# A change to a kernel

A Trainium2 kernel in raw Bass. Each change is traced through the code before it is run; then its result is given, and at the end why.

## The inputs

From the reference program:

~~~python
D_MODEL = 1024
BATCH = 1
SEQ = 1024
DEPTH = 2
GRID_W = 64
CTX_LEN = 256
N_MIXERS = 2
MIXER_MLA = 0
MIXER_CONV = 1
N_A = (DEPTH + 1) // 2
N_B = DEPTH // 2
MLA_HEADS = 8
Q_LORA = 384
KV_LORA = 128
NOPE_DIM = 128
ROPE_DIM = 64
V_DIM = 128
QK_DIM = NOPE_DIM + ROPE_DIM
ROPE_THETA = 10000.0
Q_BLOCK = 128
CONV_WIDTH = 31
FFN_DIM = 2816
FFN_CONV_WIDTH = 3
EPS = 1e-6
kernel_name = "hybrid_mla_conformer_dit_block"
_drawn_inputs = setup_inputs
def setup_inputs(seed: int = 0) -> dict:
    key = jax.random.key(seed)
    ks = iter(jax.random.split(key, 40))
    f32 = jnp.float32
    D = D_MODEL
    def nrm(shape, scale):
        return jax.random.normal(next(ks), shape, f32) * scale
    def gain(shape):
        return 1.0 + nrm(shape, 0.05)
    return {
        "x": nrm((BATCH, SEQ, D), 1.0),
        "c": nrm((BATCH, D), 1.0),
        "ctx": nrm((BATCH, CTX_LEN, D), 1.0),
        "c_ctx": nrm((D,), 1.0),
        "w_mod": nrm((DEPTH, D, 6 * D), 0.5 * D ** -0.5),
        "b_mod": nrm((DEPTH, 6 * D), 0.01),
        "g_pre_mix": gain((DEPTH, D)),
        "g_post_mix": gain((DEPTH, D)),
        "g_pre_ffn": gain((DEPTH, D)),
        "g_post_ffn": gain((DEPTH, D)),
        "mla_w_dqkv": nrm((N_A, D, Q_LORA + KV_LORA + ROPE_DIM), D ** -0.5),
        "mla_g_q": gain((N_A, Q_LORA)),
        "mla_w_uq": nrm((N_A, Q_LORA, MLA_HEADS * QK_DIM), Q_LORA ** -0.5),
        "mla_g_kv": gain((N_A, KV_LORA)),
        "mla_w_ukv": nrm((N_A, KV_LORA, MLA_HEADS * (NOPE_DIM + V_DIM)), KV_LORA ** -0.5),
        "mla_w_o": nrm((N_A, MLA_HEADS * V_DIM, D), (MLA_HEADS * V_DIM) ** -0.5),
        "cv_w_pw1": nrm((N_B, D, 2 * D), D ** -0.5),
        "cv_b_pw1": nrm((N_B, 2 * D), 0.01),
        "cv_w_dw": nrm((N_B, CONV_WIDTH, D), CONV_WIDTH ** -0.5),
        "cv_b_dw": nrm((N_B, D), 0.01),
        "cv_g_ln": gain((N_B, D)),
        "cv_b_ln": nrm((N_B, D), 0.01),
        "cv_w_pw2": nrm((N_B, D, D), D ** -0.5),
        "cv_b_pw2": nrm((N_B, D), 0.01),
        "ffn_w_up": nrm((DEPTH, D, 2 * FFN_DIM), D ** -0.5),
        "ffn_w_dw": nrm((DEPTH, FFN_CONV_WIDTH, 2 * FFN_DIM), FFN_CONV_WIDTH ** -0.5),
        "ffn_b_dw": nrm((DEPTH, 2 * FFN_DIM), 0.01),
        "ffn_w_down": nrm((DEPTH, FFN_DIM, D), FFN_DIM ** -0.5),
    }
def setup_inputs(seed=0):
    import zlib
    import numpy as np
    out = dict(_drawn_inputs(seed))
    spreads = {}
    factors = {'g_pre_mix': 3.317,
     'g_post_mix': 2.821,
     'g_post_ffn': 2.79,
     'mla_g_q': 8.0,
     'mla_g_kv': 3.296,
     'cv_b_pw1': 30.586,
     'cv_b_dw': 22.934,
     'cv_g_ln': 3.549,
     'cv_b_ln': 38.613,
     'cv_b_pw2': 28.891,
     'ffn_b_dw': 8.0}
    for name, (base, spread) in spreads.items():
        noise = np.random.default_rng([zlib.crc32(name.encode()), seed]).standard_normal(out[name].shape)
        drawn = base * np.exp(spread * noise) if base else spread * noise
        out[name] = jnp.asarray(drawn.astype(out[name].dtype))
    for name, factor in factors.items():
        out[name] = (out[name] * factor).astype(out[name].dtype)
    return out
~~~

## The kernel

This version passes the check below. Parts that the changes do not touch are left out, as marked.

~~~python
import math
from contextlib import ExitStack
import concourse.bass as bass
from concourse import mybir
P = 128
D = 1024
L = 1024
CTX = 256
KEYS = L + CTX
CB = D // P
HALF = 512
HEADS = 8
ROPE = 64
GRID_W = 64
NKB = KEYS // P
# ... lines 16 to 22 left out
U_DQKV, U_HEAD, U_WO = 0, 5, 13
# ... lines 24 to 43 left out
PE_TAPS, PE_TAPS_LAST = 10, HALF_TAPS - 1
F_A, F_T, F_RT, F_ACCX, F_RAW, F_SQ, F_ACC, F_MD, F_END = 0, 8192, 10240, 11520, 11776, 13824, 15872, 16896, 19968
F_LATSQ = 5632
R_H, R_W, R_G = 19968, 36352, 44544
R_MOD0, R_KRW = 44544, 50688
R_CQ, R_K0, R_V0, R_V1, R_K1, R_PT, R_CKV, R_KR, R_Q = 19968, 26112, 28672, 31232, 33792, 40448, 44544, 47104, 49664
SPARE = 52736
REGIONS = (("low", 0, 15872), ("set", 15872, 19968), ("acts", 19968, 36352), ("weights", 36352, 44544), ("high", 44544, 53760))
T_1, T_2, T_3 = 15872, 44544, 48640
RING, ACC_Y, ACC_X, DIAG = 8192, 10240, 10752, 11264
X_RES, X_RES_LATE = (15872, 44544), 0
SIG, CONV_SUM, TAP_DIAGS, CONV_U, CONV_ACC = 8192, 10240, 15872, 28160, 31360
NEXT_H = (44544, 19968)
S_1, S_6, S_5, S_7, U_G, U_V, MAIN_T, SUMS = 0, 512, 1024, 1536, 2048, 3072, 4096, 6144
FIRST_T, FIRST_SUMS = 8192, (10240, 10752, 11264, SPARE)
PRODUCTS = (("gate", 0, "a"), ("s2", 1, "b"), ("s1", 2, "c"), ("s3", 3, "b"), ("gate", 4, "a"), ("s4", 5, "c"), ("val", 6, "b"))
BANKS = ({"a": 5, "c": 6, "b": 7}, {"a": 1, "c": 2, "b": 3})
def slot_of(u):
    return u if u < U_HEAD else (u - U_HEAD) % 2 if u < U_WO else (u - U_WO) % 4
# ... lines 63 to 87 left out
    at, count = {}, [0] * 4
# ... lines 89 to 93 left out
    for kind, n, slot in order:
        count[slot] += 1
        at[kind, n] = slot, 16 * count[slot]
    return at
LAND = landings()
def dn_landing(layer, d):
    s, before = d % 8, layer * (17 if d % 8 < 4 else 16)
# ... lines 101 to 124 left out
    for n, (b, half, c, k) in enumerate(order):
# ... lines 126 to 140 left out
    for n, (kind, what) in list(freed.items()):
        if kind == "add_next":
            freed[n] = freed[index[(*what, 1)]]
    before = {key: max([n + 1 for n, s in enumerate(stats[:stats.index(key)]) if s[2] == key[2]], default=0) for key in stats}
    return index, freed, sums, before
SQ_INDEX, SQ_FREED, SQ_SUMS, STAT_BEFORE = squares()
# ... lines 147 to 149 left out
        self.engine, self.sem, self.n, self.term = engine, sem, 0, 0
# ... lines 151 to 163 left out
def build(nc, xT, ctxT, units, modw, vecs, ident_d, fold_d, cs_d, outT):
    F32, F32R = mybir.dt.float32, mybir.dt.float32r
    ALU, ACT, AX = mybir.AluOpType, mybir.ActivationFunctionType, mybir.AxisListType
    MUL, ADD, SUB = ALU.mult, ALU.add, ALU.subtract
    xs_d = nc.dram_tensor("residual", (CB, P, L), F32, kind="Internal").ap()
    os_d = nc.dram_tensor("heads_out", (HEADS, P, L), F32, kind="Internal").ap()
    g_d = nc.dram_tensor("gated", (FB, P, L), F32, kind="Internal").ap()
    with ExitStack() as ctx:
        F, R = {}, {}
        for name, at, end in REGIONS:
            if at:
                with nc.sbuf_tensor(f"{name}_f32r", [P, end - at], F32R) as R[at]:
# ... lines 176 to 178 left out
        S = ctx.enter_context(nc.sbuf_tensor("small", [P, NC_SMALL], F32))
        ones = ctx.enter_context(nc.sbuf_tensor("ones", [P, P], F32))
        ident = ctx.enter_context(nc.sbuf_tensor("ident", [P, P], F32))
        PS = ctx.enter_context(nc.psum_tensor("psum", [P, 8 * HALF], F32))
        def sem(name):
            return ctx.enter_context(nc.semaphore(name))
        small_in, ctx_in, table_in = sem("small_in"), sem("ctx_in"), sem("table_in")
        x_in = [sem(f"x_in{s}") for s in range(CB // 2)]
        raw_in = [sem(f"raw_in{s}") for s in range(4)]
        dn_in = [sem(f"dn_in{s}") for s in range(8)]
        w_hi, w_lo = sem("w_hi"), sem("w_lo")
        mm_done, mm_free = sem("mm_done"), sem("mm_free")
        const_set = sem("const_set")
        sq_ready, sq_used = sem("sq_ready"), sem("sq_used")
        dq_in = [sem(f"dq_in{u}") for u in range(U_HEAD)]
        sums_out, std_ready, diag_ready, rt_out = sem("sums_out"), sem("std_ready"), sem("diag_ready"), sem("rt_out")
        rows_done, row_out, cols_out = sem("rows_done"), sem("row_out"), sem("cols_out")
        ctx_sq, ctx_added, kv_sq, shift_out, h_used, kr_turned, kr_folded = (
            sem("ctx_sq"), sem("ctx_added"), sem("kv_sq"), sem("shift_out"), sem("h_used"), sem("kr_turned"), sem("kr_folded"))
        silu_c = sem("silu_c")
        scale_in = [sem(f"scale_in{j}") for j in range(CB // 2)]
        shift_in = [sem(f"shift_in{k}") for k in range(CB)]
        mod_in = [sem(f"mod_in{s}") for s in range(2)]
        mod_acc, mod_mm, mod_out = sem("mod_acc"), sem("mod_mm"), sem("mod_out")
        ht_ready, h_act, h_hi, h_lo = sem("ht_ready"), sem("h_act"), sem("h_hi"), sem("h_lo")
        latent_in, mmx_done, lat_scaled, lat_hi, lat_lo = (
            sem("latent_in"), sem("mmx_done"), sem("lat_scaled"), sem("lat_hi"), sem("lat_lo"))
        pj_done, pj_free, pj_t, pj_hi, fold_done = sem("pj_done"), sem("pj_free"), sem("pj_t"), sem("pj_hi"), sem("fold_done")
        s_done, s_max, s_free, p_ready = sem("s_done"), sem("s_max"), sem("s_free"), sem("p_ready")
        tp_done, tp_hi, tp_lo, pt_free, o_free = sem("tp_done"), sem("tp_hi"), sem("tp_lo"), sem("pt_free"), sem("o_free")
        o_stored = [sem(f"o_stored{s}") for s in range(2)]
        blk_in = [sem(f"blk_in{k}") for k in range(CB)]
        y_out, sq_new, sq_added, sq_one = sem("y_out"), sem("sq_new"), sem("sq_added"), sem("sq_one")
        stat_sums, stat_std, stat_diag, stat_rt = sem("stat_sums"), sem("stat_std"), sem("stat_diag"), sem("stat_rt")
        y_scaled, x_new, x_pool, x_out, t_new, t_hi, t_lo, t_act, centred, mean_out, sq_pair = (
            sem("y_scaled"), sem("x_new"), sem("x_pool"), sem("x_out"), sem("t_new"), sem("t_hi"), sem("t_lo"), sem("t_act"), sem("centred"), sem("mean_out"), sem("sq_pair"))
        b_new, b_pool, b_hi, b_lo = sem("b_new"), sem("b_pool"), sem("b_hi"), sem("b_lo")
        s_new, s1_out, u_new, c22_new, c_new = sem("s_new"), sem("s1_out"), sem("u_new"), sem("c22_new"), sem("c_new")
        tap_mid, tap_g, tap_v, silu_g, g_new, g_out, g_hi, g_lo = (
# ... lines 218 to 223 stand in the diff
            return next(start for _, start, end in REGIONS if start <= at and at + n <= end)
        def f(at, n=L):
            start = region(at, n)
            return F[start][:, at - start:at - start + n]
        def r(at, n=L):
            start = region(at, n)
            return R[start][:, at - start:at - start + n]
        def A(k):
            return f(F_A + k * L)
        def h(k, part, half=None):
            at = R_H + part * CB * L + k * L
            return r(at) if half is None else r(at + half * HALF, HALF)
# ... lines 236 to 241 left out
        def raw(s):
            return f(F_RAW + s * L)
        def dq_raw(u):
            return f(F_RAW + u * L if u < 2 else F_MD + (u - 2) * L)
        def w(slot, part, at=0, n=L):
            base = R_W + slot * 2 * L if not isinstance(slot, int) or slot < 4 else R_KRW
            return r(base + part * L + at, n)
# ... lines 249 to 254 left out
        def bank(b, n=HALF, at=0):
            return PS[:, b * HALF + at:b * HALF + at + n]
        RT_POST, RT_PRE, STAT = bank(1), bank(7), 3
        RT, RTX, RTKV = PS[:, 4 * HALF:6 * HALF], bank(6, CTX), PS[:, 2 * HALF:2 * HALF + KEYS]
        CQ, CKV, KRT = [f(F_A + k * L) for k in range(3)], f(3072, KEYS), f(4352, KEYS)
# ... lines 260 to 268 left out
        ODD_SUM = bank(2)
        def scale_w(k, n=1):
            return f(R_H + k * L, n * L)
        def shift_w(k):
            return f(R_MOD0 + k * L)
        def mod_acc_at(t):
            return f(SPARE) if t % 3 == 1 else f(F_MD + 2 * L)
        def conv_out(i):
            return bank(4 + i % 2)
        def tap(t, i):
            return V[:, V_WDW + t * CB + i:V_WDW + t * CB + i + 1]
        def tap_sum(j, i):
            return S[:, C_WS + j * CB + i:C_WS + j * CB + i + 1] if j < HALF_TAPS - 1 else tap(TAPS - 1, i)
# ... lines 282 to 291 left out
        def half_unit(slot):
            return [[r(R_W + slot * L + part * HALF + k * P, P) for part in range(2)] for k in range(CB // 2)]
# ... lines 294 to 318 left out
            return A_half(k, 0) if b % 2 and half else f(X_RES[b % 2] + k * HALF, HALF)
        FOLD = f(F_ACCX, P)
        CS, ROPET, OST = f(F_SQ), [f(F_SQ + L + i * HALF, HALF) for i in range(2)], [f(F_ACC + i * HALF, HALF) for i in range(2)]
# ... lines 322 to 328 stand in the diff
            if not isinstance(value, int) or value > 0:
# ... lines 330 to 342 stand in the diff
        def head_of(par, i):
            c = (par + 1) // 2
            return (2 * i + c, c)
        def half_steps(step):
            step(0, 0, 0, turned=False, weighed=False)
            step(1, 1, 0, weighed=False)
# ... lines 349 to 351 left out
            step(16, 4, 3, scored=False)
            step(17, 5, 3, scored=False, turned=False)
        block = ctx.enter_context(nc.Block())
        @block.sync
        def _(sp):
            sp.dma_start(V[:, :], vecs).then_inc(small_in, 16)
# ... lines 358 to 360 left out
            for u in range(2):
                sp.dma_start(dq_raw(u), units[u]).then_inc(dq_in[u], 16)
# ... lines 363 to 365 left out
            for k in range(CB):
                sp.dma_start(shift_w(k), modw[0, k]).then_inc(shift_in[k], 16)
            sp.dma_start(f(F_T, CB * CTX).rearrange("p (k n) -> p k n", k=CB), ctxT.rearrange("k p n -> p k n")).then_inc(ctx_in, 16)
            for u in range(2, U_HEAD):
                sp.dma_start(dq_raw(u), units[u]).then_inc(dq_in[u], 16)
            def load_unit(kind, n, u):
                slot = LAND[kind, n][0]
                sp.dma_start(raw(slot), units[u]).then_inc(raw_in[slot], 16)
            def load_units(first, last):
                for u in range(first, last):
                    wait(sp, w_lo, u - 1)
                    load_unit("unit", u, u)
            def load_up(layer, v):
                if v >= 4:
                    j, val = divmod(v - 4, 2)
                    sp.wait_ge(w_lo, W_FFN[layer] + (v - 3 if j < 3 else 6 + 7 * (j - 3) + 6 + val))
                load_unit(f"up{layer}", v, U_FFN[layer] + v)
            def load_residual(b, half):
                for k in range(CB):
                    src = xT if b == 0 else xs_d
                    sp.dma_start(x_res(b, half, k), src[k][:, half * HALF:(half + 1) * HALF]).then_inc(blk_in[k], 16)
            def store_x(b, half, k):
                if b == 3 and half and k % 2:
                    sp.wait_ge(x_pool, k // 2 + 1)
# ... lines 390 to 397 left out
            def load_down(layer, turn, j, gated):
# ... lines 399 to 411 left out
                if gated:
                    half = turn // 2
                    sp.wait_ge(g_out, 16 * (FB * layer + j + 1))
# ... lines 415 to 417 left out
                sp.dma_start(f(F_RAW + at, HALF), src).then_inc(dn_in[s], 16)
# ... lines 419 to 426 left out
            def ffn(layer, b):
# ... lines 428 to 440 left out
                for turn in range(4):
                    for j in range(FB):
# ... lines 443 to 449 left out
                        if turn == 1 and j == 4:
                            sp.wait_ge(mm_done, op_done(layer, MAIN - 1, 6))
                            sp.wait_ge(x_out, 16 * 16 * b)
# ... lines 453 to 457 left out
                        if turn == 3 and j == 15:
                            if b == 1:
                                sp.wait_ge(t_lo, T_BASE[1, 0] + CB)
# ... lines 461 to 470 stand in the diff
            sp.wait_ge(mod_mm, 11)
            sp.wait_ge(h_hi, 3 * CB)
            load_residual(0, 0)
            load_units(U_WO + 6, U_WO + 8)
            for v in range(2, 4):
                sp.wait_ge(w_lo, W_WO + 5 + v)
# ... lines 477 to 479 left out
            for q in range(4):
                sp.wait_ge(w_lo, W_FFN[0] + 139 + 3 * FB + 2 * q + 16)
# ... lines 482 to 484 left out
            for q in range(4, 2 * CB):
                sp.wait_ge(w_lo, W_PW1 + q - 3)
                load_unit("pw1", q, U_PW1 + q)
            for n in range(CB):
                sp.wait_ge(w_lo, W_PW1 + 2 * CB + n - 3)
                load_unit("pw2", n, U_PW2 + n)
            sp.wait_ge(conv_done, CB)
            sp.wait_ge(x_out, 16 * 32)
            load_residual(2, 0)
            for v in range(4):
                sp.wait_ge(w_lo, W_PW2 + 5 + v)
# ... lines 496 to 500 left out
            sp.wait_ge(x_out, 16 * 64)
            sp.wait_ge(g_out, 16 * 2 * FB)
        @block.gpsimd
        def _(pool):
# ... lines 505 to 508 left out
            for t in range(10):
                for k in range(2):
                    pool.dma_start(f(F_MD + k * L), modw[t + 2, k]).then_inc(mod_in[k], 16)
                acc = mod_acc_at(t)
                for k in range(CB):
# ... lines 514 to 518 left out
                    else:
                        chain(pool.tensor_scalar(part, part, S[:, C_SC + 2 * k:C_SC + 2 * k + 1], 1.0, MUL, MUL))
                        add = pool.tensor_tensor(acc, acc, part, ADD)
# ... lines 522 to 528 left out
            def add_square(b, half, c, k):
# ... lines 530 to 534 left out
                if k == 1:
                    if STAT_BEFORE[b, half, c]:
                        pool.wait_ge(stat_sums, STAT_BEFORE[b, half, c])
                    first = ring(SQ_INDEX[b, half, c, 0])
                else:
                    pool.wait_ge(sq_added, n_added[0])
                    first = acc
# ... lines 542 to 567 left out
            def ffn(layer, b):
# ... lines 569 to 575 left out
                for k in range(4):
                    pool.tensor_tensor(A_half(4 + k, 0), A_half(4 + k, 0), A_half(4 + k, 1), SUB).then_inc(b_pool, 1)
# ... lines 578 to 608 left out
        def _(act):
            n_h, n_stat, n_square = [0], [0], [0]
            def copy(out, in_, scale=1.0):
                return act.activation(out, in_, ACT.Copy, scale=scale)
            def raw_count(u):
                return 16 * ((u - U_HEAD) // 2 + 1)
            def split(u):
                if u < U_HEAD:
                    act.wait_ge(dq_in[u], 16)
                    src = dq_raw(u)
                else:
                    act.wait_ge(raw_in[(u - U_HEAD) % 2], raw_count(u))
                    src = raw((u - U_HEAD) % 2)
                if u == U_HEAD:
                    act.wait_ge(mm_done, M_DQKV + 1)
                elif u == U_WO + 1:
                    act.wait_ge(pj_done, 10 * HEADS)
                elif u >= U_WO + 2:
                    act.wait_ge(pt_free, 4 + 16 * NKB)
                copy(r(mixer_at(u - U_WO), L) if u >= U_WO else w(slot_of(u), 0), src).then_inc(w_hi, 1)
            def square_full(n, src):
                wait(act, sq_used, n - 2 if n < CB else n - 3)
                act.activation(sq(n), src, ACT.Square).then_inc(sq_ready, 1)
            def std(at, width, n, sums, b=7):
                act.wait_ge(sums_out, sums)
                act.activation(S[:, C_STD:C_STD + n], bank(b, n, at), ACT.Sqrt, scale=1.0 / width,
# ... lines 635 to 639 left out
            act.dma_start(ident[:, :], ident_d).then_inc(small_in, 16)
# ... lines 641 to 646 left out
            for k in range(CB):
                act.wait_ge(x_in[k // 2], 16)
                square_full(k, A(k))
                if k == 3:
                    act.wait_ge(rows_done, 1)
                    copy(ROWS[0:2, 0:HALF], PS[0:2, 0:HALF]).then_inc(row_out, 1)
# ... lines 653 to 655 left out
            copy(ROWS[0:2, 0:HALF], PS[0:2, 0:HALF]).then_inc(row_out, 1)
            act.wait_ge(shift_out, 1)
            for k in range(CB):
                h_parts(A(k), h(k, 0), S[:, C_MOD + k:C_MOD + k + 1])
                if k == 4:
                    act.wait_ge(ctx_in, 16)
                    act.wait_ge(sq_used, CB - 1)
                    act.activation(f(F_SQ, CB * CTX), f(F_T, CB * CTX), ACT.Square).then_inc(ctx_sq, 1)
# ... lines 664 to 668 left out
            def latent(k):
                act.wait_ge(mm_done, M_DQKV + k + 1)
                copy(CQ[k], pair(k)).then_inc(mm_free, 1)
# ... lines 672 to 681 left out
            copy(CKV[:, 0:CTX], bank(6, CTX)).then_inc(latent_in, 1)
            copy(KRT[:, 0:CTX], bank(6, CTX, CTX)).then_inc(latent_in, 1)
            std(N_Q, QLORA_B * P, CB, 3)
            act.wait_ge(mm_done, M_DQKV + 4)
            copy(CKV[:, CTX:], pair(1)).then_inc(mm_free, 1)
# ... lines 687 to 689 left out
            act.activation(f(F_T, KEYS), CKV, ACT.Square).then_inc(kv_sq, 1)
            std(N_KV, P, NKB, 4)
            for k in range(QLORA_B):
                act.wait_ge(lat_scaled, k + 1)
                act.wait_ge(h_used, k + 1)
                copy(r(R_CQ + k * L), CQ[k]).then_inc(lat_hi, 1)
            act.wait_ge(lat_scaled, QLORA_B + 1)
            copy(r(R_CKV, KEYS), CKV).then_inc(lat_hi, 1)
            def piece_hi(head, par, i, first=False):
                kind, start, width = PIECES[i]
                if kind == "qr":
                    act.wait_ge(fold_done, 2 * head + (start // HALF + 1))
                else:
                    act.wait_ge(pj_done, 10 * head + (i + 1))
                src = piece_bank(i, width, first)
                copy(piece_at(kind, par, start, width, 0), src).then_inc(pj_hi, 1)
            def head_unit(head, c, i):
                act.wait_ge(raw_in[(c + 1) % 2], 16 * i + raw_count(U_HEAD + c + 1))
                if isinstance(head, int) and head == 0:
                    act.wait_ge(mm_done, M_DQKV + 2)
# ... lines 710 to 715 stand in the diff
                act.activation(Pt(par, s), PS[:, 0:KEYS], ACT.Exp, bias=S[:, C_NM + c:C_NM + c + 1], scale=SCALE,
                               accum_out=S[:, C_RS + c:C_RS + c + 1]).then_inc(s_free, 1)
            def tp_copy(n, par, kb):
                kbn = NKB * par + kb
# ... lines 720 to 732 stand in the diff
                        heads_back(k)
                    split(U_WO + 1)
                for s in range(4):
                    turns = list(TURNS[s]) if turned else []
                    if turns:
                        tp_copy(n - 1, par - 1, turns.pop(0))
                    if scored:
                        exps(n, par, s)
# ... lines 741 to 753 stand in the diff
                        head_hi(s)
                if isinstance(n, int) and n == 2 * HEADS:
                    for k in (5, 6):
                        heads_back(k)
            def heads_back(k):
                for half in range(2):
                    act.wait_ge(o_stored[half], 16 * k + 32)
                act.dma_start(A(k), os_d[k]).then_inc(blk_in[k], 16)
            def head_hi(k):
                act.wait_ge(blk_in[k], 16)
                copy(h(k, 0), A(k)).then_inc(h_hi, 1)
            piece_hi(0, 0, 0, True)
            act.wait_ge(kr_folded, 1)
            copy(r(R_KR, CTX), bank(5, CTX)).then_inc(lat_hi, 1)
            act.wait_ge(kr_folded, 2)
            copy(r(R_KR + CTX), pair(0)).then_inc(lat_hi, 1)
# ... lines 770 to 784 left out
            def unit_hi(kind, n, at, sem_, free):
                slot, landed = LAND[kind, n]
                act.wait_ge(raw_in[slot], landed)
                act.wait_ge(sem_, free)
                copy(r(at), raw(slot)).then_inc(w_hi, 1)
            def square(src, b, half, c, k, **bias):
# ... lines 791 to 793 left out
                if n >= 4:
                    kind, count = SQ_FREED[n - 4]
                    act.wait_ge({"add": sq_added, "one": sq_one, "pair": sq_pair, "stat": stat_sums}[kind], count)
# ... lines 797 to 860 left out
            def ffn(layer, b):
# ... lines 862 to 888 left out
                def op_hi(p, i):
                    what = PRODUCTS[i][0]
                    if what in ("gate", "val"):
                        slot, landed = LAND[f"up{layer}", 2 * p + 6 + (what == "val")]
# ... lines 893 to 1092 left out
        def _(dve):
            n_norm, n_h, n_diag, n_rt, n_stat = [0], [0], [0], [0], [0]
            chain = Chain(dve, dve_chain)
            def split(u):
                hi, lo = (r(mixer_at(u - U_WO) + part * L) if u >= U_WO else w(slot_of(u), part) for part in range(2))
                dve.wait_ge(w_hi, u + 1)
                src = dq_raw(u) if u < U_HEAD else raw((u - U_HEAD) % 2)
                dve.tensor_tensor(lo, src, hi, SUB).then_inc(w_lo, 1)
            def add_square(n):
                first = n in (1, CB + 1)
# ... lines 1103 to 1162 left out
            dve.tensor_copy(ROWS[0:2, HALF:L], PS[0:2, HALF:L]).then_inc(row_out, 1)
# ... lines 1164 to 1172 left out
            dve.tensor_tensor(f(F_ACCX, CTX), f(F_SQ, CTX), f(F_SQ + CTX, CTX), ADD).then_inc(ctx_added, 1)
# ... lines 1174 to 1194 left out
            dve.scalar_tensor_tensor(out=CKV, in0=CKV, scalar=V[:, V_GKV:V_GKV + 1], in1=RTKV,
                                     op0=MUL, op1=MUL).then_inc(lat_scaled, 1)
            def latent_low(at, n, src, part):
                dve.tensor_tensor(r(at + part, n), src, r(at, n), SUB).then_inc(lat_lo, 1)
# ... lines 1199 to 1203 left out
            latent_low(R_CKV, KEYS, CKV, KEYS)
            dve.wait_ge(table_in, 32)
            dve.wait_ge(mm_done, M_DQKV + 5)
            dve.tensor_tensor(KRT[:, CTX:], pair(0), CS, MUL).then_inc(kr_turned, 1)
            def turn_rotary(head, i):
                kind, start, width = PIECES[i]
# ... lines 1210 to 1228 stand in the diff
                chain(dve.reduce_max(S[:, C_MX + c:C_MX + c + 1], PS[:, 0:KEYS], AX.X))
                dve.tensor_scalar(S[:, C_NM + c:C_NM + c + 1], S[:, C_MX + c:C_MX + c + 1], -SCALE, None, MUL).then_inc(s_max, 1)
            def scales(n, par, s):
# ... lines 1232 to 1235 left out
            def tp_sub(n, par, kb):
                kbn = NKB * par + kb
                dve.wait_ge(tp_hi, NKB * n + (kb + 1))
                at = R_PT + (kbn % 4) * L
                dve.tensor_tensor(r(at + HALF, HALF), bank(3 + kbn % 2), r(at, HALF), SUB).then_inc(tp_lo, 1)
# ... lines 1241 to 1244 left out
            def head_lo(k):
                dve.wait_ge(h_hi, n_h[0] + k + 1)
                dve.tensor_tensor(h(k, 1), A(k), h(k, 0), SUB).then_inc(h_lo, 1)
            def step(n, par, i, scored=True, turned=True, weighed=True):
                for s in range(4):
                    if isinstance(n, int) and n == 2 * HEADS:
                        if s == 0:
                            split(U_WO + 1)
                        else:
                            dve.wait_ge(pt_free, 4 + 15 * NKB)
                            head_lo(s - 1)
                    turns = list(TURNS[s]) if turned else []
                    if scored:
                        maxes(n, par, s)
                        if s == 0 and par == 2:
                            mod_add(3 * i + 2, 3 * CB * i + 2 * CB, CB)
                        if s == 0 and par == 4:
                            mod_add(3 * i + 4, 3 * CB * i + 3 * CB, 2 * CB)
# ... lines 1263 to 1270 stand in the diff
                    if turns:
# ... lines 1272 to 1280 stand in the diff
            turn_rotary(0, 1)
            dve.wait_ge(lat_hi, QLORA_B + 2)
            latent_low(R_KR, CTX, bank(5, CTX), KEYS)
            dve.wait_ge(lat_hi, QLORA_B + 3)
            latent_low(R_KR + CTX, L, pair(0), KEYS)
            dve.wait_ge(lat_lo, QLORA_B + 3)
            for n, q in enumerate((2, 3, 1, 4)):
                piece_lo(0, 0, q, n + 1)
# ... lines 1289 to 1295 left out
            split(U_WO + 2)
            dve.wait_ge(pt_free, 4 + 16 * NKB)
# ... lines 1298 to 1304 left out
            def unit_lo(kind, n, at):
                dve.wait_ge(w_hi, {"up0": W_FFN[0], "pw1": W_PW1, "pw2": W_PW2, "up1": W_FFN[1]}[kind] + n + 1)
                dve.tensor_tensor(r(at + L), raw(LAND[kind, n][0]), r(at), SUB).then_inc(w_lo, 1)
# ... lines 1308 to 1631 left out
        def _(pe):
            n_h, n_diag, n_stat, n_rt, n_mm = [0], [0], [0], [0], [M_WO]
            def three(out, w_parts, x_parts, first, last, continued=False):
                (wh, wl), (xh, xl) = w_parts, x_parts
                pe.matmul(out, wl, xh, start=first, stop=False, skip_group_check=continued)
                pe.matmul(out, wh, xl, start=False, stop=False, skip_group_check=continued)
                return pe.matmul(out, wh, xh, start=False, stop=last, skip_group_check=continued)
# ... lines 1639 to 1728 left out
            pe.wait_ge(w_lo, 5)
# ... lines 1730 to 1742 left out
            for k in range(CB):
                up_block(4, 4, 4, 0, k).then_inc(mm_done if k == CB - 1 else h_used, 1)
                if k == 1:
                    pe.wait_ge(kv_sq, 1)
                    col_sums(F_T, N_KV, True, True, NKB).then_inc(sums_out, 1)
                if k == 4:
                    spread(NKB, b=2)
            def key_fold():
                pe.wait_ge(table_in, 32)
                pe.wait_ge(latent_in, 2)
                pe.wait_ge(lat_scaled, QLORA_B)
                pe.matmul(bank(5, CTX), FOLD[0:ROPE, :], KRT[0:ROPE, 0:CTX], start=True, stop=True).then_inc(kr_folded, 1)
                pe.wait_ge(kr_turned, 1)
# ... lines 1756 to 1762 stand in the diff
                    pe.wait_ge(w_lo, head + (U_HEAD + 1))
                if first and i == 4:
                    pe.wait_ge(pj_free, 1)
                elif not first:
                    pe.wait_ge(pj_free, 10 * head + (i - 1))
# ... lines 1768 to 1778 stand in the diff
                    mm = three(out, [w(slot, p, 6 * P, P) for p in range(2)],
                               [r(R_CKV + p * KEYS + start, width) for p in range(2)], True, True)
                else:
                    for kb in range(QLORA_B):
                        if i == 0 and isinstance(head, int) and head == 0:
                            pe.wait_ge(lat_lo, kb + 1)
# ... lines 1785 to 1791 stand in the diff
                    if i == 1 and isinstance(head, int) and head == 0:
                        pe.wait_ge(table_in, 32)
                    pe.wait_ge(pj_t, 2 * head + (start // HALF + 1))
# ... lines 1795 to 1801 stand in the diff
                    pe.wait_ge(lat_lo, QLORA_B + 3)
                q = (par % 2) * HALF + s * P
                for at, width in KP:
                    three(PS[:, at:at + width], [r(R_Q + p * L + q, P) for p in range(2)],
                          [r(KS[(par // 2) % 2] + p * KEYS + at, width) for p in range(2)], True, False)
                    pe.matmul(PS[:, at:at + width], r(R_Q + 2 * L + q, P), r(R_KR + KEYS + at, width), start=False, stop=False)
                    mm = pe.matmul(PS[:, at:at + width], r(R_Q + 2 * L + q, P), r(R_KR + at, width), start=False, stop=True)
                mm.then_inc(s_done, 1)
            def turn(n, par, kb):
                kbn = NKB * par + kb
                if kb == 0:
                    pe.wait_ge(p_ready, 4 * n + 4)
                pe.wait_ge(tp_lo, NKB * n + (kb + 1))
                for s in range(4):
                    mm = pe.transpose(bank(3 + kbn % 2, P, s * P), Pt(par, s)[:, kb * P:(kb + 1) * P], ident[:, :])
                mm.then_inc(tp_done, 1)
            def weigh(n, par, kb, head):
                kbn = NKB * par + kb
# ... lines 1820 to 1854 stand in the diff
                            weigh(n - back, par - back, kb, 2 * i + (par - back) // 2)
                    if turns:
# ... lines 1857 to 1863 stand in the diff
                        fold(head, p)
            for p in FIRST_ORDER:
                for q in p:
                    piece(0, 0, q, 2 if q == 1 else None, True)
# ... lines 1868 to 1901 left out
            def mixer(b, w0, m0):
                x = halves(0)
                assert n_mm[0] == m0
                if b == 0:
                    for units, blocks in (((0, 1), range(CB - 1)), ((2, 3), range(CB - 1)), ((0, 1, 2, 3), (CB - 1,))):
                        for k in blocks:
                            pe.wait_ge(h_lo, n_h[0] + k + 1)
                            for n in units:
                                pe.wait_ge(w_lo, w0 + n + 1)
# ... lines 1911 to 2141 left out
    for hd in range(HEADS):
# ... lines 2143 to 2183 left out
~~~

## The check

Each version is built for the chip and then run in the instruction-level simulator with its race detector on. The run must end, and the outputs must be finite and agree with the reference within bounds. A version can fail by a data race, a semaphore race, a deadlock, NaN or inf, wrong values, a read of memory that it has not written, or a refusal by the build. The simulator fills memory that was never written with NaN and refuses most reads of bytes that still belong to an earlier tile.

## Change 1, to the kernel above

~~~diff
--- before.py
+++ after.py
@@ -218,6 +218,7 @@
             sem("tap_mid"), sem("tap_g"), sem("tap_v"), sem("silu_g"), sem("g_new"), sem("g_out"), sem("g_hi"), sem("g_lo"))
         sig_ready, u_ready, diag_in, start_in, taps_done, conv_done, conv_free, conv_sum = (
             sem("sig_ready"), sem("u_ready"), sem("diag_in"), sem("start_in"), sem("taps_done"), sem("conv_done"), sem("conv_free"), sem("conv_sum"))
+        ct_done, ct_hi, ct_lo, uv_hi, uv_lo, w_sum_hi = sem("ct_done"), sem("ct_hi"), sem("ct_lo"), sem("uv_hi"), sem("uv_lo"), sem("w_sum_hi")
         ws_ready, u_even, odd_in, odd_done = sem("ws_ready"), sem("u_even"), sem("odd_in"), sem("odd_done")
         dve_chain, pool_chain = sem("dve_chain"), sem("pool_chain")
         def region(at, n):
@@ -322,7 +323,8 @@
         UO, UE, UV = [[f(CONV_U + (3 * s + n) * (HALF + 16), HALF + 16) for s in range(2)] for n in range(3)]
         TAP_E, TAP_O, TAP_V = [[f(CONV_ACC + (3 * s + n) * (HALF + 8), HALF + 1 if n == 0 else HALF) for s in range(2)] for n in range(3)]
         EVEN_2 = f(CONV_ACC + 4 * (HALF + 8), HALF + 1)
-        VS, KS = [R_V0, R_V1], [R_K0, R_K1]
+        KS = [R_K0, R_K1]
+        CT, CT_PS = R_V0, PS[:, 3 * HALF:3 * HALF + KEYS]
         def Pt(n, s):
             return f(F_A + ((n % 2) * 4 + s) * KEYS, KEYS)
         def wait(engine, s, value):
@@ -330,13 +332,25 @@
                 engine.wait_ge(s, value)
         KP = [(0, HALF), (HALF, HALF), (2 * HALF, CTX)]
         PIECES = [("q", 0, HALF), ("qr", 0, HALF), ("k", *KP[0]), ("k", *KP[2]), ("k", *KP[1]),
-                  ("q", HALF, HALF), ("qr", HALF, HALF)] + [("v", a, n) for a, n in KP]
-        PIECES_AT = [[5], [6], [7, 8], [9]], [[0], [1, 2], [3, 4], []]
+                  ("o", 0, HALF), ("q", HALF, HALF), ("qr", HALF, HALF), ("o", 0, CTX), ("o", CTX, CTX)]
+        HI_COUNT = (1, 2, 3, 4, 5, 5, 6, 7)
+        PIECES_AT = [[6], [7], [8, 9], []], [[0], [1, 2], [3, 4], [5]]
         TURNS = [[0, 1], [2, 3, 4], [5, 6], [7, 8, 9]]
         WEIGHS = [[7, 8, 9], [0, 1], [2, 3, 4], [5, 6]]
         def piece_at(kind, head, start, n, part):
-            base = VS[head % 2] if kind == "v" else KS[head % 2] if kind == "k" else {"q": R_Q, "qr": R_Q + 2 * L}[kind]
-            return r(base + part * (KEYS if kind in "vk" else L) + start, n)
+            base = KS[head % 2] if kind == "k" else {"q": R_Q, "qr": R_Q + 2 * L}[kind]
+            return r(base + part * (KEYS if kind == "k" else L) + start, n)
+        def value_w(slot, part):
+            return r(R_V1 + (2 * slot + part) * P, P)
+        def weighed_at(part, start=0, n=HALF):
+            return r(R_V1 + 4 * P + part * HALF + start, n)
+        def active(p, n, scored, weighed):
+            return weighed if PIECES[p][0] == "o" else scored and not (isinstance(n, int) and n == 2 * HEADS - 1)
+        def counts(n, p):
+            steps = {(-1, 4): 2, (0, 7): 3, (1, 4): 2, (2 * HEADS - 2, 9): 6, (2 * HEADS - 1, 5): 3, (2 * HEADS, 9): 6}
+            return steps.get((n, p), 1) if isinstance(n, int) else 1
+        def out_head(par, i):
+            return 2 * i + (par - 2) // 2
         def piece_bank(i, width, first=False):
             return bank(1 + i if first and i in (2, 3) else 6 + i % 2, width)
         FIRST_ORDER = ((0,), (1, 2, 3), (4,))
@@ -461,10 +475,24 @@
                             else:
                                 sp.wait_ge(x_out, 16 * (16 * b + CB))
                             load_residual(b, 1)
-            load_units(U_HEAD, U_WO + 4)
+            def store_out(n):
+                head, half = n // 2, n % 2
+                sp.wait_ge(pj_free, 10 * (head + 1 + half) + (6 if half else 10))
+                sp.dma_start(os_d[head, :, half * HALF:(half + 1) * HALF], OST[half]).then_inc(o_stored[half], 16)
+            load_units(U_HEAD, U_HEAD + 2)
+            for hd in range(HEADS):
+                sp.wait_ge(uv_lo, hd + 1)
+                load_units(U_HEAD + hd + 2, U_HEAD + hd + 3)
+                if hd:
+                    store_out(2 * hd - 2)
+                    store_out(2 * hd - 1)
+            load_units(U_WO + 2, U_WO + 3)
             sp.wait_ge(pj_free, 10 * HEADS)
             for v in range(2):
                 load_up(0, v)
+            store_out(2 * HEADS - 2)
+            load_units(U_WO + 3, U_WO + 4)
+            store_out(2 * HEADS - 1)
             load_units(U_WO + 4, U_WO + 6)
             for half in range(2):
                 sp.wait_ge(o_stored[half], 16 * (HEADS + 1))
@@ -710,6 +738,8 @@
                 else:
                     act.wait_ge(pj_done, 10 * head)
                 copy(w((c + 1) % 2, 0), raw((c + 1) % 2)).then_inc(w_hi, 1)
+                act.wait_ge(pj_done, 10 * head + 6)
+                copy(value_w(c % 2, 0), raw(c % 2)[:, 7 * P:]).then_inc(uv_hi, 1)
             def exps(n, par, s):
                 act.wait_ge(s_max, 4 * n + (s + 1))
                 c = (par % 2) * 4 + s
@@ -720,13 +750,10 @@
                 act.wait_ge(tp_done, NKB * n + (kb + 1))
                 act.wait_ge(pt_free, NKB * n + (kb + 1))
                 copy(r(R_PT + (kbn % 4) * L, HALF), bank(3 + kbn % 2)).then_inc(tp_hi, 1)
-            def out_copy(n, par, head):
+            def out_copy(n, par, i):
                 act.wait_ge(pt_free, NKB * n + (4 + NKB))
-                half = par % 2
-                act.wait_ge(o_stored[half], 16 * head + 16)
-                copy(OST[half], bank(5)).then_inc(o_free, 1)
-                act.wait_ge(o_free, n + 2)
-                act.dma_start(os_d[head, :, half * HALF:(half + 1) * HALF], OST[half]).then_inc(o_stored[half], 16)
+                act.wait_ge(pj_done, 10 * (2 * i + par // 2) + (6 if par % 2 == 0 else 10))
+                copy(weighed_at(0), bank(5)).then_inc(w_sum_hi, 1)
             def step(n, par, i, scored=True, turned=True, weighed=True):
                 if isinstance(n, int) and n == 2 * HEADS:
                     for k in range(5):
@@ -741,13 +768,16 @@
                     if turns:
                         tp_copy(n - 1, par - 1, turns.pop(0))
                     if s == 0 and weighed:
-                        out_copy(n - 2, par - 2, 2 * i + (par - 2) // 2)
+                        out_copy(n - 2, par, i)
                     head, c = head_of(par, i)
                     if turns:
                         tp_copy(n - 1, par - 1, turns.pop(0))
-                    if scored and not (isinstance(n, int) and n == 2 * HEADS - 1):
-                        for p in PIECES_AT[par % 2][s]:
+                    for p in PIECES_AT[par % 2][s]:
+                        if PIECES[p][0] != "o" and active(p, n, scored, weighed):
                             piece_hi(head, c, p)
+                    if isinstance(n, int) and n == 0 and s == 0:
+                        act.wait_ge(ct_done, 1)
+                        copy(r(CT, KEYS), CT_PS).then_inc(ct_hi, 1)
                     if scored and s == 1 and par % 2 == 0:
                         head_unit(head, c, i)
                     if isinstance(n, int) and n == 2 * HEADS:
@@ -1210,19 +1240,27 @@
                 if kind == "qr":
                     dve.wait_ge(pj_done, 10 * head + (i + 1))
                     dve.tensor_tensor(ROPET[start // HALF], bank(6 + i % 2), CS[:, start:start + HALF], MUL).then_inc(pj_t, 1)
-            def piece_lo(head, par, i, first=None):
+            def piece_lo(head, par, i, first=None, n=-1):
                 kind, start, width = PIECES[i]
-                dve.wait_ge(pj_hi, 10 * head + (i + 1 if first is None else first + 1))
+                if kind == "o":
+                    dve.wait_ge(pj_done, 10 * head + (i + 1))
+                    half = int(i == 5)
+                    dve.wait_ge(o_stored[half], 16 * head - 16 * half)
+                    dve.tensor_copy(OST[half][:, start:start + width], piece_bank(i, width)).then_inc(pj_free, counts(n, i))
+                    return
+                dve.wait_ge(pj_hi, 7 * head + (HI_COUNT[i] if first is None else first + 1))
                 if kind == "qr":
                     below = piece_at(kind, par, start, width, 0)[ROPE:]
-                    dve.tensor_tensor(below, bank(6 + i % 2)[ROPE:], below, SUB).then_inc(pj_free, 1)
+                    dve.tensor_tensor(below, bank(6 + i % 2)[ROPE:], below, SUB).then_inc(pj_free, counts(n, i))
                 else:
                     dve.tensor_tensor(piece_at(kind, par, start, width, 1), piece_bank(i, width, first is not None),
-                                      piece_at(kind, par, start, width, 0), SUB).then_inc(pj_free, 1)
+                                      piece_at(kind, par, start, width, 0), SUB).then_inc(pj_free, counts(n, i))
             def head_unit(head, c):
                 dve.wait_ge(w_hi, U_HEAD + 2 + head)
                 other = (c + 1) % 2
                 dve.tensor_tensor(w(other, 1), raw(other), w(other, 0), SUB).then_inc(w_lo, 1)
+                dve.wait_ge(uv_hi, head + 1)
+                dve.tensor_tensor(value_w(c % 2, 1), raw(c % 2)[:, 7 * P:], value_w(c % 2, 0), SUB).then_inc(uv_lo, 1)
             def maxes(n, par, s):
                 c = (par % 2) * 4 + s
                 dve.wait_ge(s_done, 4 * n + (s + 1))
@@ -1263,8 +1301,8 @@
                     if turns:
                         tp_sub(n - 1, par - 1, turns.pop(0))
                     head, c = head_of(par, i)
-                    if scored and not (isinstance(n, int) and n == 2 * HEADS - 1):
-                        for p in PIECES_AT[par % 2][s]:
+                    for p in PIECES_AT[par % 2][s]:
+                        if active(p, n, scored, weighed):
                             turn_rotary(head, p)
                     if scored:
                         scales(n, par, s)
@@ -1272,9 +1310,15 @@
                         tp_sub(n - 1, par - 1, turns.pop(0))
                     if turns:
                         tp_sub(n - 1, par - 1, turns.pop(0))
-                    if scored and not (isinstance(n, int) and n == 2 * HEADS - 1):
-                        for p in PIECES_AT[par % 2][s]:
-                            piece_lo(head, c, p)
+                    if s == 0 and weighed:
+                        dve.wait_ge(w_sum_hi, n - 1)
+                        dve.tensor_tensor(weighed_at(1), bank(5), weighed_at(0), SUB).then_inc(o_free, 1)
+                    for p in PIECES_AT[par % 2][s]:
+                        if active(p, n, scored, weighed):
+                            piece_lo(head, c, p, n=n)
+                    if isinstance(n, int) and n == 0 and s == 0:
+                        dve.wait_ge(ct_hi, 1)
+                        dve.tensor_tensor(r(CT + KEYS, KEYS), CT_PS, r(CT, KEYS), SUB).then_inc(ct_lo, 1)
                     if scored and s == 1 and par % 2 == 0:
                         head_unit(head, c)
             piece_lo(0, 0, 0, 0)
@@ -1756,7 +1800,7 @@
                 for half in range(2):
                     mm = pe.matmul(bank(half), FOLD, KRT[:, CTX + half * HALF:CTX + (half + 1) * HALF], start=True, stop=True)
                 mm.then_inc(kr_folded, 1)
-            def piece(head, par, i, mods=None, first=False):
+            def piece(head, par, i, mods=None, first=False, outs=None, n=-1):
                 slot = par % 2
                 kind, start, width = PIECES[i]
                 if i == 0:
@@ -1768,11 +1812,12 @@
                 if mods is not None:
                     pe.wait_ge(mod_out, mods)
                 out = piece_bank(i, width, first)
-                if kind == "v":
-                    for b in range(width // P):
-                        at = start + b * P
-                        mm = three(out[:, b * P:(b + 1) * P], [r(R_CKV + p * KEYS + at, P) for p in range(2)],
-                                   [w(slot, p, 7 * P, P) for p in range(2)], True, True)
+                if kind == "o":
+                    back, done = outs
+                    if start == 0:
+                        pe.wait_ge(uv_lo, back + 1)
+                        pe.wait_ge(o_free, done)
+                    mm = three(out, [value_w((par - 1 - int(i == 5)) % 2, p) for p in range(2)], [weighed_at(p, start, width) for p in range(2)], True, True)
                 elif kind == "k":
                     if isinstance(head, int) and head == 0 and i == 2:
                         pe.wait_ge(lat_lo, QLORA_B + 1)
@@ -1785,7 +1830,7 @@
                         mm = three(out, [w(slot, p, (2 * kb + (kind == "qr")) * P, P) for p in range(2)],
                                    [r(R_CQ + (p * QLORA_B + kb) * L + start, width) for p in range(2)],
                                    kb == 0, kb == QLORA_B - 1)
-                mm.then_inc(pj_done, 1)
+                mm.then_inc(pj_done, counts(n, i))
             def fold(head, i):
                 kind, start, width = PIECES[i]
                 if kind == "qr":
@@ -1795,7 +1840,7 @@
                     pe.matmul(bank(6 + i % 2), FOLD, ROPET[start // HALF], start=True, stop=True).then_inc(fold_done, 1)
             def scores(n, par, s, head):
                 if s == 0:
-                    pe.wait_ge(pj_free, 10 * head + (7 if par % 2 else 5))
+                    pe.wait_ge(pj_free, 10 * head + (8 if par % 2 else 5))
                 if s or not (isinstance(n, int) and n == 0):
                     pe.wait_ge(s_free, 4 * n + s)
                 else:
@@ -1820,35 +1865,39 @@
                 pe.wait_ge(tp_lo, NKB * n + (kb + 3))
                 if kb == 0:
                     pe.wait_ge(o_free, n + 1)
-                    pe.wait_ge(pj_free, 10 * head + 10)
-                vs, pt = VS[(par // 2) % 2] + kb * P, R_PT + (kbn % 4) * L
-                mm = three(bank(5), [r(vs + p * KEYS, P) for p in range(2)], [r(pt + p * HALF, HALF) for p in range(2)],
+                    if isinstance(n, int) and n == 0:
+                        pe.wait_ge(ct_lo, 1)
+                pt = R_PT + (kbn % 4) * L
+                mm = three(bank(5), [r(CT + p * KEYS + kb * P, P) for p in range(2)], [r(pt + p * HALF, HALF) for p in range(2)],
                            kb == 0, kb == NKB - 1)
                 mm.then_inc(pt_free, 1)
             def step(n, par, i, scored=True, turned=True, weighed=True):
                 for s in range(4):
                     turns = list(TURNS[s]) if turned else []
-                    mods = None
+                    mods = {2: 2 * i + 3, 4: 2 * i + 4}.get(par) if s < 2 and scored else None
                     if scored:
                         scores(n, par, s, 2 * i + par // 2)
+                        if isinstance(n, int) and n == 0 and s == 0:
+                            for kb in range(NKB):
+                                mm = pe.transpose(CT_PS[:, kb * P:(kb + 1) * P], CKV[:, kb * P:(kb + 1) * P], ident[:, :])
+                            mm.then_inc(ct_done, 1)
                         if s == 0 and par == 2:
-                            pe.wait_ge(pj_free, 20 * i + 15)
+                            pe.wait_ge(pj_free, 20 * i + 16)
                             pe.wait_ge(mod_acc, 3 * i + 1)
                             mod_sums(mod_acc_at(0)).then_inc(mod_mm, 1)
-                            mods = 2 * i + 3
                         if s == 0 and par == 4:
-                            pe.wait_ge(pj_free, 20 * i + 25)
+                            pe.wait_ge(pj_free, 20 * i + 26)
                             pe.wait_ge(mod_acc, 3 * i + 3)
                             mod_sums(mod_acc_at(1)).then_inc(mod_mm, 1)
                             mod_sums(mod_acc_at(2), at=N_MOD + CB).then_inc(mod_mm, 1)
-                            mods = 2 * i + 4
                     if turns:
                         turn(n - 1, par - 1, turns.pop(0))
                     head, c = head_of(par, i)
-                    pieces = PIECES_AT[par % 2][s] if scored and not (isinstance(n, int) and n == 2 * HEADS - 1) else []
+                    pieces = [p for p in PIECES_AT[par % 2][s] if active(p, n, scored, weighed)]
+                    outs = (out_head(par, i), n)
                     for p in pieces:
                         if PIECES[p][0] == "qr":
-                            piece(head, c, p, mods)
+                            piece(head, c, p, mods if p % 2 else None, n=n)
                     back = 2 if s == 0 else 1
                     if weighed if s == 0 else turned:
                         for kb in WEIGHS[s]:
@@ -1857,7 +1906,7 @@
                         turn(n - 1, par - 1, turns.pop(0))
                     for p in pieces:
                         if PIECES[p][0] != "qr":
-                            piece(head, c, p, mods)
+                            piece(head, c, p, mods if p % 2 else None, outs=outs, n=n)
                     if turns:
                         turn(n - 1, par - 1, turns.pop(0))
                     for p in pieces:
~~~

### Trace

1. The diff, hunk by hunk.
 - Semaphores ct_done, ct_hi, ct_lo, uv_hi, uv_lo and w_sum_hi are added.
 - VS goes. CT = R_V0 holds the transposed latent (hi and lo, 2 x 1280 columns). CT_PS is PSUM banks 3, 4 and half of 5.
 - PIECES loses the three "v" entries and gains three "o" entries. PIECES_AT is renumbered, with HI_COUNT, active, counts and out_head. value_w and weighed_at live in R_V1.
 - Sync gets store_out, a reordered unit loading and waits on uv_lo.
 - ScalarE's head_unit also copies value weights. out_copy writes weighed_at(0). Step n=0 copies CT_PS.
 - VectorE's piece_lo handles "o" into OST, head_unit makes value lows, and the step makes weighed lows and CT lows.
 - TensorE's piece does "o", scores wait 8, CKV is transposed at n=0, and weigh reads CT for every head.

2. Do the piece counts stay at ten per head?
 - The prologue's pieces 0..4 with counts(-1,4)=2 give 6. At n=0, piece 6 gives 7 and piece 7 gives +3, so 10.
 - n=1 reaches 16 with (1,4):2. n=2 runs 6, 7, 8, 9 and reaches 20. n=3 runs 0..5 and reaches 26.
 - n=13 ends at 76. n=14 goes 77, 78, 79, 85. n=15 piece 5 adds 3, giving 88. n=16 goes 89, 95, and n=17 reaches 96.
 - piece_lo's waits for "o" are 86 (n=15, head 8), 89 and 90 (n=16), 96 (n=17, head 9). Each is met only by its own piece. pj_free follows the same sums in VectorE order.
 - pj_hi has seven per head, and HI_COUNT gives 5 through piece 4, then 6 and 7 for pieces 6 and 7. The counts close.

3. Do banks 6 and 7 get reused early? Piece i waits `10 * head + (i - 1)`. Piece 6 (bank 6) thus waits for piece 4, and piece 7 (bank 7) for piece 5. Only odd pieces take the mods wait: piece 1 in the prologue and piece 7 later, all in bank 7. The body of mod_sums is left out. The new 20i+16 means the first six pieces of head 2i+1 are freed, reached at n=1 (16) and n=5 (36), so no cycle arises.

4. Can raw(c) be overwritten before its value columns are read? Sync waits uv_lo hd+1 before loading U_HEAD+hd+2 into the same slot, and head_unit(head) makes that increment from `raw(c % 2)[:, 7 * P:]`. Unit U_HEAD+hd+1 is already loaded by then. At hd=7, U_WO+1 goes to raw(1) after uv_lo 8. This is ordered without a cycle.

5. Is value_w overwritten early? Head h writes its slot after pj_done 10h+6. The last reader of head h-2's weights is piece 5 at n=2h-1, which is count 10h+6. The slot read is (c-1)%2 for pieces 8 and 9, and (c-2)%2 for piece 5. At n=2, c=1 gives slot 0; at n=3, c=2 gives slot 0; both are head 0. The slots agree.

6. OST and its stores.
 - store_out(0) waits 20, store_out(1) 26, store_out(12) 80, store_out(14) 90 and store_out(15) 96, all reached in step 2.
 - piece_lo waits o_stored 16 at n=2 (head 1) and at n=3 (head 2, half 1). The removed out_copy used `16 * head + 16`, so the same initial 16 is implied. Its source is left out.
 - weighed_at(0) is rewritten at n after pj_done 16 (n=2), 20 (n=3) and so on, past its previous readers.

7. The transposes at n=0.
 - scores waits pj_free 5, met only when prologue piece 4 lifts it to 6. Pieces 2 and 3 have then left banks 3 and 4. VectorE's read of bank 5 precedes that, by `dve.wait_ge(lat_lo, QLORA_B + 3)`.
 - CKV at 3072..4352 is overwritten by Pt(0,2) and Pt(0,3). Those exps need scores issued after the transposes, and the Trainium skill's TensorE page says matmuls complete in program order.
 - ScalarE's CT write follows ct_done, hence all earlier TensorE reads of the old h data. turn(0) needs p_ready 4, after VectorE's read of CT_PS in s=0.

8. How long must CT live? Formerly V0 (28672..31232) held only even heads, and head 7 was in V1. weigh now reads `r(CT + p * KEYS + kb * P, P)` for all n, so step n=15 also reads it. WEIGHS places weigh(15, ...) at n=16 s=1..3 and n=17 s=0. Who else writes 28672..31232 by then?
 - VectorE's unchanged step does, at n=16 for s=1..3: `dve.wait_ge(pt_free, 4 + 15 * NKB)` then `head_lo(s - 1)`.
 - head_lo(k) writes h(k,1), at 19968 + 8192 + 1024k. That is 28160..29184, 29184..30208 and 30208..31232 for k=0, 1, 2. They cover all of CT.
 - The wait is 154, which says weighs 0..14 are done. The reads of weigh(15) finish at 164.

9. Does another chain order them?
 - head_lo(0) at s=1 precedes tp_sub(15,2) on VectorE, and weigh(15,0) waits tp_lo 153, which that tp_sub gives. So weigh(15,0) runs after CT's hi columns 0..511 are replaced: that alone is wrong data.
 - head_lo(1) at s=2 writes 29184..30208. weigh(15,1) reads CT's low block at 28672+1280+128 = 30080..30208, and waits only tp_lo 154, from tp_sub(15,3) in s=1.
 - VectorE goes on to tp_sub(15,4). Its tp_copy waits pt_free 155, which covers weigh(15,0) only. Weigh(15,1) gives 156, first asked for by tp_copy(15,5) in s=2, after head_lo(1) on VectorE.
 - head_lo(1) also needs head_hi(1). ScalarE reaches that at the end of its s=1, after tp_copy(15,4) and again without 156.
 - Nothing printed orders TensorE's read of 30080..30208 against VectorE's write.

10. Remaining places. o_free reaches n by the time the "o" pieces wait for n (2 at n=2, with the initial 1 that the old o_free waits imply). `pj_free, 10 * HEADS` before load_up is met at 85, after the last use of CS and ROPET at n=14. Increments above 1 on compute instructions are a small doubt: the Trainium skill's quick reference gives 1 for compute semaphores, and the builder's answer is not shown.

11. Weighing. CT is destroyed by head_lo(0..2) while the second half of head 7 still needs it. Wrong values for that half follow on every schedule. The unordered pair weigh(15,1) against head_lo(1) comes up during the run, before outputs are compared, so the race detector should report first. The forecast is a data race, with wrong values as the alternative label.

Verdict before the run: it fails with a data race (chance of passing: 4 in 100).

### Result

The version failed with a data race.

~~~text
RaceCondition: Single-core race (core 0)
WRITE(acts_f32r) without proper synchronization with prior op READ(acts_f32r) which is PE instruction #2960, but this WRITE is only synchronized with PE instructions through #2953.
Prior Instruction I-13578 :  PE Matmult out=[dt.float32@psum_set+2560:[[4096, 128], [1, 512]]] in=[dt.float32r@weights_f32r_set+6144:[[8192, 128], [1, 512]], dt.float32r@acts_f32r_set+8704:[[16384, 128], [1, 128]]] start_tensor_calc=False stop_tensor_calc=False tile_size=(128, 128) tile_position=(0, 0)  update:S[pt_free]++1
Current Instruction I-8117 : DVE TensorTensor wait:S[h_hi]>=17 out=[dt.float32r@acts_f32r_set+8192:[[16384, 128], [1, 1024]]] in=[dt.float32@low_set:[[15872, 128], [1, 1024]], dt.float32r@acts_f32r_set:[[16384, 128], [1, 1024]]] op=AluOpType.subtract  update:S[h_lo]++1
~~~

## Trying a fix

Step 8 found this fault. The message's write is `head_lo(0)` at acts+8192; its read, acts+8704 into bank 5, is CT in weigh(15, 0). The wait for 154 covers only weigh(14, 9). The writes of `head_lo(0..2)` must wait for 164, so they move to step 17, past step 16's transposes.

~~~diff
--- before.py
+++ after.py
@@ -1286,10 +1286,9 @@
             def step(n, par, i, scored=True, turned=True, weighed=True):
                 for s in range(4):
-                    if isinstance(n, int) and n == 2 * HEADS:
-                        if s == 0:
-                            split(U_WO + 1)
-                        else:
-                            dve.wait_ge(pt_free, 4 + 15 * NKB)
-                            head_lo(s - 1)
+                    if isinstance(n, int) and n == 2 * HEADS and s == 0:
+                        split(U_WO + 1)
+                    if isinstance(n, int) and n == 2 * HEADS + 1 and s:
+                        dve.wait_ge(pt_free, 4 + 16 * NKB)
+                        head_lo(s - 1)
                     turns = list(TURNS[s]) if turned else []
                     if scored:
~~~

All 160 weighs, with the initial four counts, reach 164 before `head_lo(0..2)` write over CT. VectorE has by then supplied every `tp_lo` and the last weighed low, so no cycle arises, and `h_lo` keeps its order. `head_lo(2)` ends at 31232, below `value_w`; later lows follow the wait for `pj_done` 96. The risk left is a second fault in the left-out tail or the later layers, which this race hid. Chance of passing: 82 in 100.

The patched version passed the check.

The pass confirms that `head_lo(0..2)` at n=17, behind `pt_free` 164, leave no race, deadlock or wrong value that the check reports; the patched version was not run on a chip. The patch cures the fault and keeps the change whole. It gives up those writes' overlap with step 16's weighs. For `head_lo(0)` alone 164 is more than needed: 28160..29184 meets only key blocks 0..3 of the hi columns. The check reported nothing in the left-out tail or the later layers either.

## Why change 1 failed

The deciding rule is that a write must be ordered, by a wait or a chain of waits, after every earlier read of the same bytes by another engine. The message applies it, and the Trainium skill's overview calls unsynchronised access to the same memory a real hazard.

Before the change the bound was enough: `VS` put head 7's values in `R_V1`, which starts at 31232, where `head_lo(2)` ends.

On a chip the harm is real: the code replaces latent columns that head 7 still reads.

The trace in hindsight. The forecast was right. Step 8 decided it.

Step 9 is false in "waits tp_lo 153, which that tp_sub gives". `turn(0,0)` waits `tp_lo` 1 before any `tp_sub`, so the count starts above zero, likely at 2, and `tp_sub(15,0)` in s=0 gives 153. Hence "weigh(15,0) runs after" fails: the message has that read first. "tp_sub(15,3) in s=1" as the giver of 154 is likewise `tp_sub(15,1)` in s=0.

Step 9's "Nothing printed orders" is false too, and with it step 11's unordered pair, `weigh(15,1)` and `head_lo(1)`. TensorE issues `turn(15,4)` after `weigh(15,1)`, and `tp_sub(15,4)`, which VectorE runs before `head_lo(1)`, waits through `tp_hi` and `tp_done` for that turn. The unordered write that the message reports is `head_lo(0)`; it is unordered against `weigh(15,0)` and `weigh(15,1)`. `head_lo(1)` does race, but against the later `weigh(15,4)`, whose `tp_lo` comes from `tp_sub(15,4)`, before `head_lo(1)` on VectorE. Certain corruption starts, likely, at `weigh(15,2)`.

Steps 6 and 10 inferred left-out initial counts; the patched version's pass agrees with them. Step 10's doubt about increments above 1 is settled for the builder and simulator.

To carry over. When a per-head buffer becomes one buffer read by every head, compare its columns with each later writer and check that the writer's old wait, or another chain of waits, covers the new last reader. Allow for a semaphore's starting value before claiming an order from its count.
